# A change to a kernel

A Trainium2 kernel in Tile for eight cores. Each change is traced through the code before it is run; then its result is given, and at the end why.

## The inputs

From the reference program:

~~~python
D_MODEL = 2048
BATCH = 1
SEQ = 256
DEPTH = 1
HEAD_DIM = 128
N_MIX_HEADS = D_MODEL // HEAD_DIM
N_HEADS_A = 4
N_HEADS_B = 6
N_HEADS_C = 6
DILATED_PATTERNS = ((128, 1), (512, 4), (2048, 16))
C_HEADS_PER_PATTERN = N_HEADS_C // len(DILATED_PATTERNS)
OUT_WIDTH = (N_HEADS_A + N_HEADS_B + C_HEADS_PER_PATTERN) * HEAD_DIM
MOBA_BLOCK = 256
MOBA_TOPK = 3
MOBA_Q_CHUNK = 64
SB_Q_BLOCK = 128
ROPE_THETA = 10000.0
MEM_LEN = 256
CROSS_HEADS = 4
CROSS_HEAD_DIM = 128
D_FF = 4 * D_MODEL
RMS_EPS = 1e-6
NEG_INF = -1e30
kernel_name = "hybrid_moba_stickbreak_dilated_block"
_drawn_inputs = setup_float32
def setup_float32(seed: int = 0) -> dict:
    key = jax.random.key(0)
    ks = jax.random.split(key, 17)
    f32 = jnp.float32
    def nrm(k, shape, scale):
        return jax.random.normal(k, shape, f32) * scale
    def gain(k, shape):
        return 1.0 + 0.02 * jax.random.normal(k, shape, f32)
    cw = CROSS_HEADS * CROSS_HEAD_DIM
    return {
        "x": nrm(ks[0], (BATCH, SEQ, D_MODEL), 1.0),
        "mem": nrm(ks[1], (BATCH, MEM_LEN, D_MODEL), 1.0),
        "g_mix": gain(ks[2], (DEPTH, D_MODEL)),
        "w_in": nrm(ks[3], (DEPTH, D_MODEL, 3 * N_MIX_HEADS * HEAD_DIM), D_MODEL ** -0.5),
        "g_out_a": gain(ks[4], (DEPTH, N_HEADS_A * HEAD_DIM)),
        "g_out_b": gain(ks[5], (DEPTH, N_HEADS_B * HEAD_DIM)),
        "g_out_c": gain(ks[6], (DEPTH, C_HEADS_PER_PATTERN * HEAD_DIM)),
        "w_out": nrm(ks[7], (DEPTH, OUT_WIDTH, D_MODEL), OUT_WIDTH ** -0.5),
        "g_cross": gain(ks[8], (DEPTH, D_MODEL)),
        "g_mem": gain(ks[9], (D_MODEL,)),
        "w_cq": nrm(ks[10], (DEPTH, D_MODEL, cw), D_MODEL ** -0.5),
        "w_ckv": nrm(ks[11], (DEPTH, D_MODEL, 2 * cw), D_MODEL ** -0.5),
        "w_co": nrm(ks[12], (DEPTH, cw, D_MODEL), cw ** -0.5),
        "g_mlp": gain(ks[13], (DEPTH, D_MODEL)),
        "w_up": nrm(ks[14], (DEPTH, D_MODEL, D_FF), D_MODEL ** -0.5),
        "w_down": nrm(ks[15], (DEPTH, D_FF, D_MODEL), D_FF ** -0.5),
        "g_final": gain(ks[16], (D_MODEL,)),
    }
def setup_float32(seed=0):
    import zlib
    import numpy as np
    out = dict(_drawn_inputs(seed))
    spreads = {}
    factors = {'g_out_a': 6.711,
     'g_out_b': 5.355,
     'g_out_c': 8.0,
     'g_cross': 8.0,
     'g_mem': 8.0,
     'g_mlp': 10.331,
     'g_final': 8.506}
    for name, (base, spread) in spreads.items():
        noise = np.random.default_rng([zlib.crc32(name.encode()), seed]).standard_normal(out[name].shape)
        drawn = base * np.exp(spread * noise) if base else spread * noise
        out[name] = __import__('jax').numpy.asarray(drawn.astype(out[name].dtype))
    for name, factor in factors.items():
        out[name] = (out[name] * factor).astype(out[name].dtype)
    return out
def setup_inputs():
    return {k: jnp.asarray(v).astype(jnp.bfloat16) for k, v in setup_float32(0).items()}
~~~

## The kernel

This version passes the check below.

~~~python
import numpy as np
import ml_dtypes
from concourse import mybir
import concourse.bass as bass
BF = mybir.dt.bfloat16
F32 = mybir.dt.float32
HF = mybir.dt.float16
U16 = mybir.dt.uint16
AF = mybir.ActivationFunctionType
ALU = mybir.AluOpType
AX = mybir.AxisListType
G8 = [list(range(8))]
ALLC = ("core_a", "core_b", "hbm")
NEG = -1.0e30
EPS = 1e-6
def input_shard_spec():
    return {
        "w_out": (None, None, ALLC),
        "w_cq": (None, ALLC, None),
        "w_ckv": (None, None, ("core_a", "core_b")),
        "mem": (None, "hbm", None),
        "w_co": (None, None, ALLC),
        "w_up": (None, None, ALLC),
        "w_down": (None, ALLC, None),
        "g_cross": (None, ALLC),
        "g_mlp": (None, ALLC),
        "g_final": (ALLC,),
    }
def _tables():
    inv = 1.0 / (10000.0 ** (np.arange(0, 128, 2, dtype=np.float64) / 128))
    ang = np.arange(256, dtype=np.float64)[None, :] * inv[:, None]
    cos = np.concatenate([np.cos(ang)] * 2, 0).astype(np.float32)
    sin = np.concatenate([np.sin(ang)] * 2, 0).astype(np.float32)
    trig = np.zeros((8, 128, 512), np.float32)
    flags = np.zeros((8, 128, 4), np.float32)
    tab = np.zeros((8, 128, 1024), np.float32)
    q = np.arange(256)[:, None]
    k = np.arange(256)[None, :]
    d = q - k
    for c in range(8):
        isA, isB, isC = c < 2, 2 <= c < 5, c >= 5
        if isB:
            trig[c, :, 0:256] = 1.0
            ok = d > 0
        else:
            trig[c, :, 0:256] = cos
            trig[c, :, 256:512] = sin
            ok = d >= 0
            if c == 5:
                ok = ok & (d <= 128)
            if c == 6:
                ok = ok & (d % 4 == 0)
            if c == 7:
                ok = ok & (d % 16 == 0)
        m = np.where(ok, 0.0, NEG).astype(np.float32)
        mt = m.T
        tab[c, :, 0:128] = mt[0:128, 0:128]
        tab[c, :, 128:256] = m[0:128, 0:128]
        if isB:
            kk = np.arange(128)
            tab[c, :, 256:384] = -(kk[:, None] >= kk[None, :]).astype(np.float32)
            tab[c, :, 384:512] = -1.0
        tab[c, :, 512:640] = mt[0:128, 128:256]
        tab[c, :, 640:768] = mt[128:256, 128:256]
        tab[c, :, 768:1024] = m[128:256, :]
        flags[c, :, 0] = float(not isB)
        flags[c, :, 1] = float(isA)
        flags[c, :, 2] = 1.0 - float(isA)
        flags[c, :, 3] = float(isC)
    sel = np.zeros((8, 128, 23), np.float32)
    for c in range(8):
        sel[c, :, 21] = float(c < 4)
        sel[c, :, 22] = float(c >= 4)
        sel[c, :, 20] = (1.0 / 512 if c < 2 else 1.0 / 768) ** 0.5
    for c in range(5):
        for h in range(2):
            sel[c, :, 10 * h + 2 * c + h] = 1.0
    ident = np.eye(128, dtype=np.float32)
    rot = np.zeros((128, 128), np.float32)
    for i in range(64):
        rot[i + 64, i] = -1.0
        rot[i, i + 64] = 1.0
    cst = np.concatenate([ident, rot], 1)
    return trig, np.concatenate([flags, sel], 2), tab, cst
def kernel(tc, ins, outs):
    nc = tc.nc
    V, S, P, T, Q = nc.vector, nc.scalar, nc.gpsimd, nc.tensor, nc.sync
    trig_np, flags_np, tab_np, cst_np = _tables()
    trig_d = nc.inline_tensor(trig_np.astype(np.float16), name="trig_d")
    flags_d = nc.inline_tensor(flags_np, name="flags_d")
    tab_d = nc.inline_tensor(tab_np.astype(ml_dtypes.bfloat16), name="tab_d")
    cst_d = nc.inline_tensor(cst_np.astype(ml_dtypes.bfloat16), name="cst_d")
    ENG = mybir.EngineType
    with tc.sbuf_pool(name="sb", bufs=1) as sb, tc.psum_pool(name="ps", bufs=1) as pp, \
            tc.manual_schedule(engines={ENG.PE, ENG.Activation, ENG.DVE, ENG.Pool, ENG.SP}):
        def st(name, shape, dt=BF, tag=None):
            return sb.tile(shape, dt, name=name, tag=tag or name)
        def acc(name, shape=(128, 512), dt=F32):
            return pp.tile(list(shape), dt, name=name, tag="acc", bufs=6)
        def tps(name, shape, dt=F32):
            return pp.tile(list(shape), dt, name=name, tag="tp", bufs=2)
        def after(load, trigger):
            tc.add_manual_dep(load.ins, trigger.ins.name,
                              mybir.DependencyInfo(mybir.DependencyClass.Sync, mybir.DependencyReason.DATA),
                              reason="load behind an exchange")
        gr = st("gr", [16, 128])
        S.dma_start(out=gr[:], in_=ins["g_mix"][0].rearrange("(c p) -> c p", p=128))
        cst = st("cst", [128, 256])
        S.dma_start(out=cst[:], in_=cst_d[:, :])
        S.preload_act_table_set("natural_log_exp_and_others")
        ident, rot = cst[:, 0:128], cst[:, 128:256]
        xs = st("xs", [128, 2, 2048])
        def load_x(t):
            return [Q.dma_start(out=xs[:, t, k * 1024:(k + 1) * 1024],
                                in_=ins["x"][0, t * 128:(t + 1) * 128, k * 1024:(k + 1) * 1024]) for k in range(2)]
        load_x(0)
        pid = Q.partition_id()
        w_in = ins["w_in"][0].rearrange("(c p) e -> p c e", p=128)
        wq, wk, wv = st("wq", [128, 16, 256]), st("wk", [128, 16, 256]), st("wv", [128, 16, 256])
        def load_win(w, off):
            for i in range(4):
                Q.dma_start(out=w[:, 4 * i:4 * i + 4], in_=w_in[:, 4 * i:4 * i + 4, bass.ds(pid * 256 + off, 256)])
        load_win(wk, 2048)
        trig = st("trig", [128, 512], HF)
        Q.dma_start(out=trig[:], in_=trig_d.rearrange("c p f -> (c p) f")[bass.ds(pid * 128, 128), :])
        load_win(wq, 0)
        flags = st("flags", [128, 27], F32)
        Q.dma_start(out=flags[:], in_=flags_d.rearrange("c p f -> (c p) f")[bass.ds(pid * 128, 128), :])
        tab = st("tab", [128, 1024])
        def load_tab(k):
            return Q.dma_start(out=tab[:, k * 512:(k + 1) * 512],
                               in_=tab_d.rearrange("c p f -> (c p) f")[bass.ds(pid * 128, 128), k * 512:(k + 1) * 512])
        load_tab(0)
        load_x(1)
        load_win(wv, 4096)
        ms = st("ms", [128, 1, 2048])
        wo = st("wo", [128, 12, 256])
        w_out = ins["w_out"][0].rearrange("(c p) e -> p c e", p=128)
        w_ckv = ins["w_ckv"][0].rearrange("(c p) e -> p c e", p=128)
        wkv = st("wkv", [128, 16, 256])
        xc = st("xc", [128, 2, 256])
        gr2 = st("gr2", [32, 128])
        P.dma_start(out=gr2[0:4], in_=ins["g_out_a"][0].rearrange("(c p) -> c p", p=128))
        P.dma_start(out=gr2[4:10], in_=ins["g_out_b"][0].rearrange("(c p) -> c p", p=128))
        P.dma_start(out=gr2[10:12], in_=ins["g_out_c"][0].rearrange("(c p) -> c p", p=128))
        P.dma_start(out=gr2[12:14], in_=ins["g_cross"][0].rearrange("(c p) -> c p", p=128))
        P.dma_start(out=gr2[14:16], in_=ins["g_mlp"][0].rearrange("(c p) -> c p", p=128))
        P.dma_start(out=gr2[16:32], in_=ins["g_mem"].rearrange("(c p) -> c p", p=128))
        zero = st("zero", [128, 512])
        V.memset(zero[:], 0.0)
        wrm = tps("wrm", [128, 512])
        def warm(n):
            for _ in range(n):
                T.matmul(wrm[:], zero[:, 0:128], zero[:], start=True, stop=True)
        warm(8)
        cc1 = st("cc1", [128, 4], F32)
        V.memset(cc1[:, 0:1], EPS)
        V.memset(cc1[:, 1:2], 1.0)
        V.memset(cc1[:, 2:3], float(-0.5 * np.log(128.0)))
        epsc, onec, lsc = cc1[:, 0:1], cc1[:, 1:2], cc1[:, 2:3]
        ones = st("ones", [128, 128])
        V.memset(ones[:], 1.0)
        identh = st("identh", [128, 128], HF)
        def rstd(out, ss, n, bias=None):
            S.activation(out, ss, AF.Ln, bias=epsc, scale=1.0 / n)
            if bias is None:
                S.activation(out, out, AF.Exp, scale=-0.5)
            else:
                S.activation(out, out, AF.Exp, scale=-0.5, bias=bias)
        PCS = [(0, 0, 128), (0, 128, 128), (1, 0, 128), (1, 128, 96), (1, 224, 32)]
        XS = [4, 0, 0, 0, 0]
        E6 = [(0, 0, 256), (1, 0, 128), (1, 128, 96), (1, 224, 32)]
        ev0 = [st(f"ev0{t}", [128, 8, 2], F32) for t in range(2)]
        ev1 = [st(f"ev1{t}", [128, 8, 264], HF) for t in range(2)]
        ev2 = [st(f"ev2{t}", [128, 8, 66], HF) for t in range(2)]
        ev3 = [st(f"ev3{t}", [128, 8, 64], HF) for t in range(2)]
        ev4 = [st(f"ev4{t}", [128, 8, 256]) for t in range(2)]
        ev5 = [st(f"ev5{i}", [128, 8, n + XS[i]]) for i, (t, c0, n) in enumerate(PCS)]
        ev6 = [st(f"ev6{i}", [128, 8, n + (2 if c0 + n == 256 else 0)]) for i, (t, c0, n) in enumerate(E6)]
        ev7 = st("ev7", [128, 8, 128], HF)
        evs = (ev7, *ev0, *ev1, *ev2, *ev3, *ev4, *ev5, *ev6)
        with tc.collective(replica_groups=G8, shared_outs=[e[:] for e in evs], sems=len(evs)) as cc:
            sems = dict(zip([id(e) for e in evs], cc.sems))
            AG = "R p f -> S p R f"
            A2A = "R p S f -> S p R f"
            def xchg(dst, src, **kw):
                sem = sems[id(dst)]
                inc = cc.remote_dma_broadcast_einops(dst[:].bitcast(U16), src[:].bitcast(U16), remote_sem=sem, **kw)
                trig_ = cc.last_trigger
                cc.wait_inc(sem, inc, acquire=[dst[:]])
                return trig_
            gt = st("gt", [128, 48], F32)
            gmix, gmem, gout, gcr, gml = gt[:, 0:16], gt[:, 16:32], gt[:, 32:44], gt[:, 44:46], gt[:, 46:48]
            fS, fA, nfA, fC, fN, fH0, fH1 = (flags[:, i:i + 1] for i in (0, 1, 2, 3, 24, 25, 26))
            junk = st("junk", [128, 512])
            junkv = st("junkv", [128, 512])
            def turn_pe(src, t, dg, g):
                tp = acc("tpx", (128, 4, 128))
                for c in range(4):
                    c2 = g * 4 + c
                    T.matmul(tp[:, c], src[:, t, c2 * 128:(c2 + 1) * 128], dg[:], start=(c == 0), stop=True, skip_group_check=True)
                return tp
            def turn_out(tp, dst, gains, t, g, on_act):
                if gains is None:
                    o = dst[:, g * 4:g * 4 + 4, t * 128:(t + 1) * 128]
                    S.activation(o, tp[:], AF.Copy) if on_act else V.tensor_copy(o, tp[:])
                elif on_act:
                    for c in range(4):
                        S.activation(dst[:, g * 4 + c, t * 128:(t + 1) * 128], tp[:, c], AF.Copy, scale=gains[:, g * 4 + c:g * 4 + c + 1])
                else:
                    V.tensor_tensor(dst[:, g * 4:g * 4 + 4, t * 128:(t + 1) * 128], tp[:],
                                    gains[:, g * 4:g * 4 + 4].unsqueeze(2).to_broadcast([128, 4, 128]), ALU.mult)
            def sq_part(src, t, k, ssq):
                o = k * 1024
                S.activation(junk[:, 0:512], src[:, t, o:o + 512], AF.Square, accum_out=ssq[:, 4 * t + 2 * k:4 * t + 2 * k + 1])
                V.scalar_tensor_tensor(junkv[:, 0:512], src[:, t, o + 512:o + 1024], 1.0, src[:, t, o + 512:o + 1024], ALU.mult, ALU.mult,
                                       accum_out=ssq[:, 4 * t + 2 * k + 1:4 * t + 2 * k + 2])
            ssx = st("ssx", [128, 8], F32)
            rx = st("rx", [128, 2], F32)
            hT = st("hT", [128, 16, 256], HF)
            dgx = [st(f"dgx{t}", [128, 128], HF) for t in range(2)]
            def xscale(t):
                V.tensor_reduce(rx[:, t:t + 1], ssx[:, 4 * t:4 * t + 4], AX.X, ALU.add)
                rstd(rx[:, t:t + 1], rx[:, t:t + 1], 2048.0)
                V.tensor_scalar(dgx[t][:], ident, rx[:, t:t + 1], None, ALU.mult)
            gp = tps("gp", [128, 16], BF)
            T.transpose(gp[:], gr[:], ident[0:16, 0:16])
            sq_part(xs, 0, 0, ssx)
            sq_part(xs, 0, 1, ssx)
            V.tensor_copy(gt[:, 0:16], gp[:])
            warm(5)
            xscale(0)
            tp0 = [turn_pe(xs, 0, dgx[0], g) for g in range(4)]
            for g in range(4):
                turn_out(tp0[g], hT, gmix, 0, g, g == 1)
            V.tensor_copy(identh[:], ident)
            gp1 = tps("gp1", [128, 32], BF)
            T.transpose(gp1[:], gr2[:], ident[0:32, 0:32])
            V.tensor_copy(gt[:, 32:48], gp1[:, 0:16])
            V.tensor_copy(gt[:, 16:32], gp1[:, 16:32])
            kps = {}
            def projk(t, cs):
                if 0 in cs:
                    kps[t] = acc(f"kps{t}", (128, 2, 128))
                for c in cs:
                    for h in range(2):
                        T.matmul(kps[t][:, h], wk[:, c, h * 128:(h + 1) * 128], hT[:, c, t * 128:(t + 1) * 128],
                                 start=(c == 0 and h == 0), stop=(c == 15), skip_group_check=True)
            projk(0, range(16))
            ssm = st("ssm", [128, 4], F32)
            rm = st("rm", [128, 1], F32)
            dgme = st("dgme", [128, 128], HF)
            def rope_mul(pt, nm, a, n, tt=None):
                if tt is None:
                    tt = []
                b = 256 * len(tt)
                tt.append(st(f"t{len(tt)}{nm}", [128, 2, n], HF))
                V.tensor_tensor(tt[-1][:], pt[:], trig[:, b + a:b + a + n].unsqueeze(1).to_broadcast([128, 2, n]), ALU.mult)
                return tt if len(tt) == 2 else rope_mul(pt, nm, a, n, tt)
            def rope_sum(tt, nm, n, scale):
                rp = tps(f"rp{nm}", [128, 2, n])
                T.matmul(rp[:], ident, tt[0][:], start=True, stop=False)
                T.matmul(rp[:], rot, tt[1][:], start=False, stop=True)
                r = st(f"{nm}r", [128, 2, n], HF)
                S.activation(r[:], rp[:], AF.Copy, scale=scale)
                return r
            memT = st("memT", [128, 16, 128], HF, tag="xs")
            qps = {}
            def projq(t, cs):
                if 0 in cs:
                    qps[t] = acc(f"qps{t}", (128, 2, 128))
                for c in cs:
                    for h in range(2):
                        T.matmul(qps[t][:, h], wq[:, c, h * 128:(h + 1) * 128], hT[:, c, t * 128:(t + 1) * 128],
                                 start=(c == 0 and h == 0), stop=(c == 15), skip_group_check=True)
            vps = {}
            vv = st("vv", [128, 2, 2, 128], HF)
            def projv(t, cs):
                if 0 in cs:
                    vps[t] = acc(f"vps{t}", (128, 2, 128))
                for c in cs:
                    T.matmul(vps[t][:], hT[:, c, t * 128:(t + 1) * 128], wv[:, c], start=(c == 0), stop=(c == 15))
            gsel, gown = st("gsel", [128, 2, 10], F32), st("gown", [128, 2], F32)
            def gains():
                V.tensor_tensor(gsel[:], flags[:, 4:24].rearrange("p (h j) -> p h j", h=2),
                                gout[:, 0:10].unsqueeze(1).to_broadcast([128, 2, 10]), ALU.mult)
                V.tensor_reduce(gown[:], gsel[:], AX.X, ALU.add)
                V.tensor_scalar(gown[:], gown[:], fC, None, ALU.add)
            kt = rope_mul(kps[0], "k0", 0, 128)
            projq(0, range(0, 8))
            kr = [rope_sum(kt, "k0", 128, 1.0), None]
            projq(0, range(8, 16))
            qt0 = rope_mul(qps[0], "q0", 0, 128)
            warm(2)
            qr = [rope_sum(qt0, "q0", 128, float(128 ** -0.5)), None]
            sq_part(xs, 1, 0, ssx)
            NB = [128, 256]
            maskT, maskQ = [tab[:, 0:128], tab[:, 512:768]], [tab[:, 128:256], tab[:, 768:1024]]
            negU, negO = tab[:, 256:384], tab[:, 384:512]
            mnb = [st(f"mnb{t}", [128, 2]) for t in range(2)]
            m4 = [st(f"m4{t}", [128, 2], F32) for t in range(2)]
            zc = [st(f"zc{t}", [128, 2, NB[t]], F32) for t in range(2)]
            sp = [st(f"sp{t}", [128, 2, NB[t]], HF) for t in range(2)]
            pT = [st(f"pT{t}", [128, 2, NB[t]], HF) for t in range(2)]
            dgm = [st(f"dgm{t}", [128, 2, 128]) for t in range(2)]
            cfac = [st(f"cfac{t}", [128, 2], F32) for t in range(2)]
            mmin = [st(f"mmin{t}", [128, 2], F32) for t in range(2)]
            sc = [st(f"sc{t}", [128, 2], F32) for t in range(2)]
            pe1 = [st(f"pe1{t}", [128, 264], HF) for t in range(2)]
            os_ = [st(f"os{t}", [128, 2, 128], HF) for t in range(2)]
            sT, sq, lp = [None, None], [None, None], [None, None]
            PS = {}
            def att_sT(t):
                n = NB[t]
                sT[t] = acc(f"sT{t}", (128, 2, n))
                T.matmul(sT[t][:], ident, maskT[t].unsqueeze(1).to_broadcast([128, 2, n]), start=True, stop=False, skip_group_check=True)
                for h in range(2):
                    for b in range(t + 1):
                        T.matmul(sT[t][:, h, b * 128:(b + 1) * 128], kr[b][:, h], qr[t][:, h], start=False,
                                 stop=(h == 1 and b == t), skip_group_check=True)
                V.tensor_scalar(zc[t][:], sT[t][:], 40.0, None, ALU.min)
            def att_se(t):
                S.activation(zc[t][:], zc[t][:], AF.Exp)
            def att_sl(t):
                S.activation(zc[t][:], zc[t][:], AF.Ln, bias=onec)
            def att_sq(t):
                n = NB[t]
                sq[t] = acc(f"sq{t}", (128, 2, n))
                T.matmul(sq[t][:], ident, maskQ[t].unsqueeze(1).to_broadcast([128, 2, n]), start=True, stop=False, skip_group_check=True)
                for h in range(2):
                    for b in range(t + 1):
                        T.matmul(sq[t][:, h, b * 128:(b + 1) * 128], qr[t][:, h], kr[b][:, h], start=False, stop=(h == 1 and b == t), skip_group_check=True)
                pay = V.tensor_reduce(mnb[t][:], sq[t][:], AX.X, ALU.max, negate=True)
                V.tensor_scalar(m4[t][:], mnb[t][:], fS, None, ALU.mult)
                xchg(ev0[t], m4[t], repeat=AG)
                V.tensor_tensor(dgm[t][:], ident.unsqueeze(1).to_broadcast([128, 2, 128]), m4[t][:].unsqueeze(2).to_broadcast([128, 2, 128]), ALU.mult)
                return pay
            def att_sp(t):
                V.scalar_tensor_tensor(sp[t][:], sT[t][:], 60000.0, zc[t][:], ALU.min, ALU.max)
            def att_p(t):
                for b in range(t + 1):
                    T.matmul(sT[t][:, :, b * 128:(b + 1) * 128], ones[:], dgm[t][:], start=False, stop=False, skip_group_check=True)
                T.matmul(sT[t][:], negU, sp[t][:], start=False, stop=(t == 0), skip_group_check=True)
                if t:
                    T.matmul(sT[t][:, :, 0:128], negO, sp[t][:, :, 128:256], start=False, stop=True, skip_group_check=True)
                S.activation(pT[t][:], sT[t][:], AF.Exp)
            def att_v(t):
                S.activation(vv[:, t], vps[t][:], AF.Copy)
            def att_o1(t):
                V.tensor_reduce(mmin[t][:], ev0[t][:, 5:8].rearrange("p r h -> p h r"), AX.X, ALU.min)
                V.tensor_tensor(mmin[t][:], mmin[t][:], m4[t][:], ALU.subtract)
                S.activation(cfac[t][:], mmin[t][:], AF.Exp, scale=fC)
            def att_o2(t):
                lp[t] = tps(f"lp{t}", [128, 2])
                for h in range(2):
                    for b in range(t + 1):
                        T.matmul(lp[t][:, h:h + 1], pT[t][:, h, b * 128:(b + 1) * 128], ones[:, 0:1], start=(h == 0 and b == 0), stop=(b == t), skip_group_check=True)
                o = PS["o", t] = acc(f"o{t}", (128, 2, 128))
                for h in range(2):
                    for b in range(t + 1):
                        T.matmul(o[:, h], pT[t][:, h, b * 128:(b + 1) * 128], vv[:, b, h], start=(h == 0 and b == 0), stop=(b == t), skip_group_check=True)
                pes = pe1[t][:, 256:264].bitcast(F32)
                V.tensor_scalar(sc[t][:], lp[t][:], fA, nfA, ALU.mult, ALU.add)
                V.reciprocal(sc[t][:], sc[t][:])
                V.tensor_tensor(sc[t][:], sc[t][:], cfac[t][:], ALU.mult)
                V.tensor_tensor(pes[:, 2:4], lp[t][:], cfac[t][:], ALU.mult)
            def att_o3(t):
                V.tensor_tensor(os_[t][:], PS["o", t][:], sc[t][:].unsqueeze(2).to_broadcast([128, 2, 128]), ALU.mult)
            def att_send(t):
                pes = pe1[t][:, 256:264].bitcast(F32)
                tp = tps("tpo", [128, 2, 128], HF)
                for h in range(2):
                    T.transpose(tp[:, h], os_[t][:, h], identh[:])
                for h in range(2):
                    S.activation(junk[:, 0:128], os_[t][:, h], AF.Square, scale=fN, accum_out=pes[:, h:h + 1])
                pay = V.tensor_tensor(pe1[t][:, 0:256].rearrange("p (h q) -> p h q", h=2), tp[:],
                                      gown[:].unsqueeze(2).to_broadcast([128, 2, 128]), ALU.mult)
                xchg(ev1[t], pe1[t], repeat=AG)
                return pay
            att_sT(0)
            att_se(0)
            att_sl(0)
            t00 = att_sq(0)
            for i in range(3):
                after(Q.dma_start(out=wo[:, 4 * i:4 * i + 4], in_=w_out[:, 4 * i:4 * i + 4]), t00)
            for k in range(2):
                after(Q.dma_start(out=ms[:, 0, k * 1024:(k + 1) * 1024], in_=ins["mem"][0][:, k * 1024:(k + 1) * 1024]), t00)
            projv(0, range(0, 12))
            att_sp(0)
            sq_part(xs, 1, 1, ssx)
            att_p(0)
            projv(0, range(12, 16))
            gains()
            att_v(0)
            att_o1(0)
            att_o2(0)
            V.tensor_reduce(rx[:, 1:2], ssx[:, 4:8], AX.X, ALU.add)
            rstd(rx[:, 1:2], rx[:, 1:2], 2048.0)
            att_o3(0)
            V.tensor_scalar(dgx[1][:], ident, rx[:, 1:2], None, ALU.mult)
            t10 = att_send(0)
            tp1 = [turn_pe(xs, 1, dgx[1], g) for g in range(4)]
            wcq = st("wcq", [128, 2, 512])
            wco = st("wco", [128, 4, 256])
            wup = st("wup", [128, 16, 1024])
            w_up = ins["w_up"][0].rearrange("(c p) e -> p c e", p=128)
            def load_up(a, b, trigger):
                for c in range(a, b):
                    after(Q.dma_start(out=wup[:, c], in_=w_up[:, c]), trigger)
            def load_cq(trigger):
                after(Q.dma_start(out=wcq[:], in_=ins["w_cq"][0].rearrange("(c p) e -> p c e", p=128)), trigger)
            def load_co(trigger):
                after(Q.dma_start(out=wco[:], in_=ins["w_co"][0].rearrange("(c p) e -> p c e", p=128)), trigger)
            kc, vc, vT = st("kc", [128, 256], HF), st("vc", [128, 256], HF), st("vT", [128, 256], HF)
            pe7 = st("pe7", [128, 8, 128], HF)
            kvt = st("kvt", [128, 256], HF)
            def kvproj(cs):
                if 0 in cs:
                    PS["kv"] = [acc(f"kvp{h}", (128, 128)) for h in range(2)]
                for c in cs:
                    for h in range(2):
                        T.matmul(PS["kv"][h][:], wkv[:, c, h * 128:(h + 1) * 128], memT[:, c], start=(c == 0), stop=(c == 15))
            def kvsend():
                pv = pe7[:].rearrange("p (a l b) t -> p a l b t", a=2, l=2)
                pay = None
                for h in range(2):
                    o, i_ = pv[:, :, h], PS["kv"][h][:].unsqueeze(1).unsqueeze(1).to_broadcast([128, 2, 2, 128])
                    pay = S.activation(o, i_, AF.Copy) if h else V.tensor_copy(o, i_)
                xchg(ev7, pe7, rearrange=A2A)
                return pay
            def kvpick():
                V.tensor_scalar(kvt[:], ev7[:, 0:2].rearrange("p r t -> p (r t)"), fH0, None, ALU.mult)
                V.scalar_tensor_tensor(kc[:], ev7[:, 2:4].rearrange("p r t -> p (r t)"), fH1, kvt[:], ALU.mult, ALU.add)
                P.tensor_scalar(vt2[:, 0], ev7[:, 4:6].rearrange("p r t -> p (r t)"), fH0, None, ALU.mult)
                P.tensor_scalar(vt2[:, 1], ev7[:, 6:8].rearrange("p r t -> p (r t)"), fH1, None, ALU.mult)
                P.tensor_tensor(vT[:], vt2[:, 0], vt2[:, 1], ALU.add)
            vt2 = st("vt2", [128, 2, 256], HF)
            def vturn():
                vp = acc("vtp", (128, 2, 128), HF)
                for j in range(2):
                    T.transpose(vp[:, j], vT[:, j * 128:(j + 1) * 128], identh[:])
                S.activation(vc[:], vp[:].rearrange("p t d -> p (t d)"), AF.Copy)
            Lr = [st(f"Lr{t}", [128, 2], F32) for t in range(2)]
            tl = [st(f"tl{t}", [128, 2], F32) for t in range(2)]
            ss = [st(f"ss{t}", [128, 3], F32) for t in range(2)]
            p16 = [st(f"p16{t}", [128, 3, 256], HF) for t in range(2)]
            x1g = [st(f"x1g{t}", [128, 2, 128], HF) for t in range(2)]
            x1m = [st(f"x1m{t}", [128, 2, 128], F32) for t in range(2)]
            xsq = [st(f"xsq{t}", [128, 2, 128]) for t in range(2)]
            x2 = [st(f"x2{t}", [128, 256], F32) for t in range(2)]
            pe2 = [st(f"pe2{t}", [128, 8, 66], HF) for t in range(2)]
            for t in range(2):
                V.memset(pe2[t][64:128, :, 64:66], 0.0)
            def op1(t):
                e = ev1[t]
                es = e[:, :, 256:264].bitcast(F32)
                mt, msq = (st(f"{n}{t}", [128, 2, 128], HF) for n in ("mix", "msq"))
                mf = mt[:].rearrange("p h t -> p (h t)")
                V.tensor_tensor(mf, e[:, 5, 0:256], e[:, 6, 0:256], ALU.add)
                V.tensor_tensor(mf, mf, e[:, 7, 0:256], ALU.add)
                S.activation(msq[:], mt[:], AF.Square, scale=1.0 / 16)
                PS["mg", t], PS["msq", t] = mt, msq
            def op1b(t):
                es = ev1[t][:, :, 256:264].bitcast(F32)
                V.tensor_reduce(Lr[t][:], es[:, 5:8, 2:4].rearrange("p r s -> p s r"), AX.X, ALU.add)
                V.reciprocal(Lr[t][:], Lr[t][:])
                V.tensor_reduce(ss[t][:, 0:1], es[:, 0:2, 0:2], AX.XY, ALU.add)
                V.tensor_reduce(ss[t][:, 1:2], es[:, 2:5, 0:2], AX.XY, ALU.add)
                rstd(ss[t][:, 0:2], ss[t][:, 0:2], 1.0)
            def op2(t, Rs):
                e = ev1[t]
                if 0 in Rs:
                    PS["pAB", t] = [acc(f"pAB{t}{i}", (128, 256)) for i in range(2)]
                pAB = PS["pAB", t]
                for R in Rs:
                    for h in range(2):
                        T.matmul(pAB[int(R > 1)][:], e[:, R, h * 128:(h + 1) * 128], wo[:, 2 * R + h],
                                 start=(R in (0, 2) and h == 0), stop=(h == 1 and R in (1, 4)))
            def op3a(t):
                pC = PS["pC", t] = acc(f"pC{t}", (128, 2, 256))
                for h in range(2):
                    T.matmul(pC[:, h], PS["mg", t][:, h], woc[:, h], start=(h == 0), stop=True, skip_group_check=True)
            def op3b(t):
                csp = PS["cs", t] = tps("cs", [128, 2])
                for h in range(2):
                    T.matmul(csp[:, h:h + 1], PS["msq", t][:, h], ones[:, 0:1], start=(h == 0), stop=True, skip_group_check=True)
            pcs = [st(f"pcs{t}", [128, 256], HF) for t in range(2)]
            def op4(t):
                S.activation(pcs[t][:], PS["pC", t][:, 0], AF.Copy, scale=Lr[t][:, 0:1])
                V.tensor_tensor(tl[t][:], Lr[t][:], PS["cs", t][:], ALU.mult)
                V.scalar_tensor_tensor(tl[t][:], tl[t][:], 1.0, Lr[t][:], ALU.mult, ALU.mult, accum_out=ss[t][:, 2:3])
                rstd(ss[t][:, 2:3], ss[t][:, 2:3], 1.0)
                V.scalar_tensor_tensor(pcs[t][:], PS["pC", t][:, 1], Lr[t][:, 1:2], pcs[t][:], ALU.mult, ALU.add)
            def op5(t):
                for i in range(2):
                    S.activation(p16[t][:, i], PS["pAB", t][i][:], AF.Copy, scale=ss[t][:, i:i + 1])
            def op6(t):
                V.tensor_scalar(p16[t][:, 2], pcs[t][:], ss[t][:, 2:3], None, ALU.mult)
            def x1a(t):
                x1T = PS["x1T", t] = acc(f"x1T{t}", (128, 2, 128))
                for i in (4, 0, 2, 1):
                    for j in range(2):
                        src = xc[:, t, j * 128:(j + 1) * 128] if i == 4 else p16[t][:, i, j * 128:(j + 1) * 128]
                        T.matmul(x1T[:, j], src, ident if i == 4 else identh[:], start=(i == 4 and j == 0), stop=(i == 1), skip_group_check=True)
                V.tensor_tensor(x1g[t][:], x1T[:], gcr.unsqueeze(2).to_broadcast([128, 2, 128]), ALU.mult)
            def x1s(t):
                S.activation(xsq[t][:], PS["x1T", t][:], AF.Square)
            def xsum(t):
                V.tensor_tensor(x2[t][:], xc[:, t], p16[t][:, 0], ALU.add)
                V.tensor_tensor(x2[t][:], x2[t][:], p16[t][:, 1], ALU.add)
                V.tensor_tensor(x2[t][:], x2[t][:], p16[t][:, 2], ALU.add)
            def x1b(t):
                qp = [acc(f"qp{t}{g}", (128, 2, 128)) for g in range(2)]
                for h in range(4):
                    for j in range(2):
                        T.matmul(qp[h // 2][:, h % 2], wcq[:, j, h * 128:(h + 1) * 128], x1g[t][:, j],
                                 start=(h % 2 == 0 and j == 0), stop=(j == 1), skip_group_check=True)
                s1p = tps("s1p", [64, 2])
                for u in range(2):
                    for j in range(2):
                        T.matmul(s1p[:, u:u + 1], xsq[t][:, j, u * 64:(u + 1) * 64], ones[:, 0:1], start=(u == 0 and j == 0), stop=(j == 1), skip_group_check=True)
                V.tensor_copy(pe2[t][:, 0:4, 0:64], qp[0][:].rearrange("p h (u q) -> p (h u) q", u=2))
                S.activation(pe2[t][:, 4:8, 0:64], qp[1][:].rearrange("p h (u q) -> p (h u) q", u=2), AF.Copy)
                pay = V.tensor_copy(pe2[t][0:64, :, 64:66].bitcast(F32).rearrange("p (h u) o -> p h (u o)", h=4),
                              s1p[:].unsqueeze(1).to_broadcast([64, 4, 2]))
                xchg(ev2[t], pe2[t], rearrange=A2A)
                return pay
            def x1c(t):
                V.tensor_tensor(x1m[t][:], PS["x1T", t][:], gml.unsqueeze(2).to_broadcast([128, 2, 128]), ALU.mult)
            r1 = [st(f"r1{t}", [64, 1], F32) for t in range(2)]
            nm = [st(f"nm{t}", [64, 1], F32) for t in range(2)]
            px = [st(f"px{t}", [64, 256], HF) for t in range(2)]
            lx = [st(f"lx{t}", [128, 64], F32) for t in range(2)]
            pxT = [st(f"pxT{t}", [128, 2, 64], HF) for t in range(2)]
            pe3 = [st(f"pe3{t}", [128, 64], HF) for t in range(2)]
            qc = [st(f"qc{t}", [128, 64], HF) for t in range(2)]
            def cr0(t):
                e = ev2[t]
                qs = tps("qs", [128, 64])
                for R in range(8):
                    T.matmul(qs[:], identh[:], e[:, R, 0:64], start=(R == 0), stop=(R == 7))
                V.tensor_copy(qc[t][:], qs[:])
                V.tensor_reduce(r1[t][:], e[0:64, :, 64:66].bitcast(F32).rearrange("p r o -> p (r o)"), AX.X, ALU.add)
                S.activation(r1[t][:], r1[t][:], AF.Ln, bias=epsc[0:64], scale=1.0 / 2048)
                S.activation(r1[t][:], r1[t][:], AF.Exp, scale=-0.5, bias=lsc[0:64])
            def cr1(t):
                e = ev2[t]
                sx = acc(f"sx{t}", (64, 256))
                T.matmul(sx[:], qc[t][:], kc[:], start=True, stop=True)
                V.reduce_max(nm[t][:], sx[:], axis=AX.X, negate=True)
                V.tensor_tensor(nm[t][:], nm[t][:], r1[t][:], ALU.mult)
                S.activation(px[t][:], sx[:], AF.Exp, bias=nm[t][:], scale=r1[t][:])
            def cr2(t):
                ptp = tps("ptp", [128, 2, 64], HF)
                for j in range(2):
                    T.transpose(ptp[:, j], px[t][:, j * 128:(j + 1) * 128], identh[0:64, 0:64])
                PS["ptp", t] = ptp
            def cr3a(t):
                V.tensor_copy(pxT[t][:], PS["ptp", t][:])
            def cr3(t):
                lb = acc(f"lb{t}", (128, 64))
                for j in range(2):
                    T.matmul(lb[:], ones[:], pxT[t][:, j], start=(j == 0), stop=(j == 1))
                ox = acc(f"ox{t}", (128, 64))
                for j in range(2):
                    T.matmul(ox[:], vc[:, j * 128:(j + 1) * 128], pxT[t][:, j], start=(j == 0), stop=(j == 1))
                V.reciprocal(lx[t][:], lb[:])
                pay = V.tensor_tensor(pe3[t][:], ox[:], lx[t][:], ALU.mult)
                xchg(ev3[t], pe3[t], repeat=AG)
                return pay
            def co(t):
                oT = ev3[t][:].rearrange("p (h u) q -> p h (u q)", h=4)
                x2p = [acc(f"x2p{t}{j}", (128, 128)) for j in range(2)]
                pe4 = st(f"pe4{t}", [128, 256])
                for j in range(2):
                    for h in range(4):
                        T.matmul(x2p[j][:], wco[:, h, j * 128:(j + 1) * 128], oT[:, h], start=(h == 0), stop=(h == 3))
                    pay = V.scalar_tensor_tensor(pe4[:, j * 128:(j + 1) * 128], x2p[j][:], gml[:, j:j + 1], x1m[t][:, j], ALU.mult, ALU.add)
                xchg(ev4[t], pe4, repeat=AG)
                return pay
            ss2 = st("ss2", [128, 2], F32)
            def resid(t):
                oT = ev3[t][:].rearrange("p (h u) q -> p h (u q)", h=4)
                x2q = acc(f"x2q{t}", (128, 256))
                for h in range(4):
                    T.matmul(x2q[:], oT[:, h], wco[:, h], start=(h == 0), stop=(h == 3))
                V.tensor_tensor(x2[t][:], x2[t][:], x2q[:], ALU.add)
                S.activation(junk[:, 0:256], x2[t][:], AF.Square, accum_out=ss2[:, t:t + 1])
            w_dn = ins["w_down"][0].rearrange("(c p) e -> p c e", p=128)
            wdn = []
            gfin = st("gfin", [128, 256])
            def load_down(a, b, gate=None):
                for k in range(a, b):
                    i = k // 2
                    if k % 2 == 0:
                        wdt[i] = st(f"wdn{i}", [128, 2, 2048], tag=("wk", "wq", "wv", "ms")[i])
                    ld = Q.dma_start(out=wdt[i][:, k % 2], in_=w_dn[:, k])
                    if gate is not None:
                        after(ld, gate)
                    wdn.append(wdt[i][:, k % 2])
            wdt = {}
            up = {}
            u2 = [st(f"u2{t}", [128, 8, 128]) for t in range(2)]
            def mlp_up(t, cs):
                if 0 in cs:
                    up[t] = [acc(f"up{t}{b}", (128, 4, 128)) for b in range(2)]
                for c in cs:
                    for f in range(8):
                        T.matmul(up[t][f // 4][:, f % 4], wup[:, c, f * 128:(f + 1) * 128], ev4[t][:, c // 2, (c % 2) * 128:(c % 2) * 128 + 128],
                                 start=(c == 0 and f % 4 == 0), stop=(c == 15), skip_group_check=True)
            def mlp_act(t):
                for b in range(2):
                    ur = st(f"ur{b}", [128, 4, 128], F32)
                    S.activation(ur[:], up[t][b][:], AF.Relu)
                    V.tensor_tensor(u2[t][:, 4 * b:4 * b + 4], ur[:], ur[:], ALU.mult)
            woc = st("woc", [128, 2, 256], HF)
            after(Q.dma_start(out=xc[:], in_=ins["x"][0].rearrange("(t p) d -> p t d", p=128)[:, :, bass.ds(pid * 256, 256)]), t10)
            load_cq(t10)
            for i in range(4):
                if i == 3:
                    after(load_tab(1), t10)
                after(Q.dma_start(out=wkv[:, 4 * i:4 * i + 4], in_=w_ckv[:, 4 * i:4 * i + 4]), t10)
            turn_out(tp1[0], hT, gmix, 1, 0, False)
            turn_out(tp1[1], hT, gmix, 1, 1, True)
            turn_out(tp1[2], hT, gmix, 1, 2, False)
            turn_out(tp1[3], hT, gmix, 1, 3, False)
            for k in range(3):
                S.activation(junk[:], ms[:, 0, k * 512:(k + 1) * 512], AF.Square, accum_out=ssm[:, k:k + 1])
            P.tensor_tensor(woc[:], wo[:, 10:12], gout[:, 10:12].unsqueeze(2).to_broadcast([128, 2, 256]), ALU.mult)
            projk(1, range(0, 16))
            op2(0, range(0, 2))
            op1(0)
            op1b(0)
            S.activation(junk[:], ms[:, 0, 1536:2048], AF.Square, accum_out=ssm[:, 3:4])
            op2(0, range(2, 3))
            kt = rope_mul(kps[1], "k1", 128, 128)
            op3a(0)
            op3b(0)
            projq(1, range(0, 6))
            op4(0)
            op2(0, range(3, 5))
            op5(0)
            op6(0)
            V.tensor_reduce(rm[:], ssm[:], AX.X, ALU.add)
            rstd(rm[:], rm[:], 2048.0)
            V.tensor_scalar(dgme[:], ident, rm[:], None, ALU.mult)
            kr[1] = rope_sum(kt, "k1", 128, 1.0)
            projq(1, range(6, 12))
            x1a(0)
            x1s(0)
            projq(1, range(12, 16))
            mt0 = turn_pe(ms, 0, dgme, 0)
            t20 = x1b(0)
            turn_out(mt0, memT, gmem, 0, 0, False)
            qt1 = rope_mul(qps[1], "q1", 128, 128)
            turn_out(turn_pe(ms, 0, dgme, 1), memT, gmem, 0, 1, True)
            turn_out(turn_pe(ms, 0, dgme, 2), memT, gmem, 0, 2, False)
            kvproj(range(0, 4))
            qr[1] = rope_sum(qt1, "q1", 128, float(128 ** -0.5))
            turn_out(turn_pe(ms, 0, dgme, 3), memT, gmem, 0, 3, True)
            kvproj(range(4, 12))
            att_sT(1)
            kvproj(range(12, 16))
            t7 = kvsend()
            att_se(1)
            t01 = att_sq(1)
            att_sl(1)
            att_sp(1)
            load_co(t7)
            load_up(0, 8, t7)
            att_o1(1)
            att_p(1)
            projv(1, range(0, 10))
            cr0(0)
            projv(1, range(10, 16))
            kvpick()
            att_v(1)
            cr1(0)
            att_o2(1)
            att_o3(1)
            warm(2)
            vturn()
            cr2(0)
            cr3a(0)
            t11 = att_send(1)
            t30 = cr3(0)
            load_up(8, 11, t30)
            warm(6)
            x1c(0)
            xsum(0)
            op2(1, range(0, 1))
            op1(1)
            op1b(1)
            t40 = co(0)
            load_up(11, 14, t40)
            op3a(1)
            op3b(1)
            op4(1)
            op2(1, range(1, 5))
            op5(1)
            op6(1)
            x1a(1)
            x1s(1)
            t21 = x1b(1)
            x1c(1)
            load_up(14, 16, t21)
            mlp_up(0, range(0, 2))
            cr0(1)
            mlp_up(0, range(2, 3))
            cr1(1)
            resid(0)
            mlp_up(0, range(3, 5))
            cr2(1)
            cr3a(1)
            mlp_up(0, range(5, 6))
            t31 = cr3(1)
            load_down(0, 1, t31)
            mlp_up(0, range(6, 9))
            t41 = co(1)
            load_down(1, 8, t41)
            Q.dma_start(out=gfin[:], in_=ins["g_final"][:].partition_broadcast(128))
            mlp_up(0, range(9, 13))
            xsum(1)
            resid(1)
            mlp_up(0, range(13, 16))
            mlp_act(0)
            mlp_up(1, range(0, 16))
            mlp_act(1)
            r2s = st("r2s", [128, 2], F32)
            x3 = st("x3", [128, 2, 256], F32)
            pe5 = [st(f"pe5{i}", [128, 8, n + XS[i]]) for i, (t, c0, n) in enumerate(PCS)]
            pe6 = [st(f"pe6{i}", [128, n + (2 if c0 + n == 256 else 0)]) for i, (t, c0, n) in enumerate(E6)]
            s3 = st("s3", [128, 2, 5], F32)
            V.memset(s3[:], 0.0)
            V.tensor_copy(pe5[0][:, :, 128:132].bitcast(F32), ss2[:].unsqueeze(1).to_broadcast([128, 8, 2]))
            rf = st("rf", [128, 2], F32)
            ot = [st(f"ot{t}", [128, 8, 256], tag=("hT", "xs")[t]) for t in range(2)]
            yps = {}
            def down(i, fs=range(8)):
                t, c0, n = PCS[i]
                if 0 in fs:
                    yps[i] = [acc(f"yp{i}{g}", (128, 4, n)) for g in range(2)]
                for f in fs:
                    wr = wdn[f].rearrange("p (S e) -> p S e", S=8)[:, :, c0:c0 + n]
                    for g in range(2):
                        T.matmul(yps[i][g][:], u2[t][:, f], wr[:, g * 4:(g + 1) * 4], start=(f == 0), stop=(f == 7))
                if 7 in fs:
                    V.tensor_copy(pe5[i][:, 0:4, 0:n], yps[i][0][:])
                    S.activation(pe5[i][:, 4:8, 0:n], yps[i][1][:], AF.Copy)
                    xchg(ev5[i], pe5[i], rearrange=A2A)
            def gather(i):
                t, c0, n = PCS[i]
                ysum = tps(f"ysum{i}", [128, n])
                e = ev5[i]
                for R in range(8):
                    T.matmul(ysum[:], ident, e[:, R, 0:n], start=(R == 0), stop=(R == 7))
                if i == 0:
                    V.tensor_reduce(r2s[:], e[:, :, n:n + 4].bitcast(F32).rearrange("p r o -> p o r"), AX.X, ALU.add)
                    V.tensor_scalar(r2s[:], r2s[:], 1.0 / 2048, EPS, ALU.mult, ALU.add)
                    V.reciprocal(r2s[:], r2s[:])
                sl = slice(c0, c0 + n)
                V.scalar_tensor_tensor(x3[:, t, sl], ysum[:], r2s[:, t:t + 1], x2[t][:, sl], ALU.mult, ALU.add)
                S.activation(junk[:, 0:n], x3[:, t, sl], AF.Square, accum_out=s3[:, t, i:i + 1])
                k = [k for k, (t_, a, m) in enumerate(E6) if t_ == t and a <= c0 < a + m][0]
                a, m = E6[k][1:]
                pay = V.tensor_tensor(pe6[k][:, c0 - a:c0 - a + n], x3[:, t, sl], gfin[:, sl], ALU.mult)
                if c0 + n == 256:
                    V.tensor_reduce(pe6[k][:, m:m + 2].bitcast(F32), s3[:, t], AX.X, ALU.add)
                if c0 + n == a + m:
                    xchg(ev6[k], pe6[k], repeat=AG)
                return pay
            def finish(t, trigger=None):
                es = [(e, c0, n) for e, (t_, c0, n) in zip(ev6, E6) if t_ == t]
                e, c0, n = es[-1]
                V.tensor_reduce(rf[:, t:t + 1], e[:, :, n:n + 2].bitcast(F32).rearrange("p r o -> p (r o)"), AX.X, ALU.add)
                rstd(rf[:, t:t + 1], rf[:, t:t + 1], 2048.0)
                hs = (0, 8) if t == 0 else (0, 4, 8)
                for a, b in zip(hs, hs[1:]):
                    m = (a + 3 * b) // 4
                    for e, c0, n in es:
                        V.tensor_scalar(ot[t][:, a:m, c0:c0 + n], e[:, a:m, 0:n], rf[:, t:t + 1], None, ALU.mult)
                        S.activation(ot[t][:, m:b, c0:c0 + n], e[:, m:b, 0:n], AF.Copy, scale=rf[:, t:t + 1])
                    if t:
                        store(t, a, b)
            def store(t, a, b):
                return Q.dma_start(out=outs[0][0, t * 128:(t + 1) * 128, a * 256:b * 256], in_=ot[t][:, a:b].rearrange("p r e -> p (r e)"))
            down(0)
            down(1)
            gather(0)
            down(2, range(0, 4))
            gather(1)
            down(2, range(4, 8))
            finish(0)
            down(3)
            gather(2)
            down(4)
            gather(3)
            tr6 = gather(4)
            after(store(0, 0, 8), tr6)
            finish(1)
~~~

## The check

Each version is built for the chip and then run in the instruction-level simulator with its race detector on. The run must end, and the outputs must be finite and agree with the reference within bounds. A version can fail by a data race, a semaphore race, a deadlock, NaN or inf, wrong values, a read of memory that it has not written, or a refusal by the build. The simulator fills memory that was never written with NaN and refuses most reads of bytes that still belong to an earlier tile. Tile gives a tile its slot at its first write; tiles of one tag take their slots in the order in which the code first writes them, while other ready work may be reordered; a deadlock over slots is found when the kernel is built.

## Change 1, to the kernel above

~~~diff
--- before.py
+++ after.py
@@ -381,10 +381,10 @@
             att_se(0)
             att_sl(0)
             t00 = att_sq(0)
+            for k in range(2):
+                after(Q.dma_start(out=ms[:, 0, k * 1024:(k + 1) * 1024], in_=ins["mem"][0][:, k * 1024:(k + 1) * 1024]), t00)
             for i in range(3):
                 after(Q.dma_start(out=wo[:, 4 * i:4 * i + 4], in_=w_out[:, 4 * i:4 * i + 4]), t00)
-            for k in range(2):
-                after(Q.dma_start(out=ms[:, 0, k * 1024:(k + 1) * 1024], in_=ins["mem"][0][:, k * 1024:(k + 1) * 1024]), t00)
             projv(0, range(0, 12))
             att_sp(0)
             sq_part(xs, 1, 1, ssx)
@@ -620,79 +620,83 @@
                 if i == 3:
                     after(load_tab(1), t10)
                 after(Q.dma_start(out=wkv[:, 4 * i:4 * i + 4], in_=w_ckv[:, 4 * i:4 * i + 4]), t10)
-            turn_out(tp1[0], hT, gmix, 1, 0, False)
-            turn_out(tp1[1], hT, gmix, 1, 1, True)
-            turn_out(tp1[2], hT, gmix, 1, 2, False)
-            turn_out(tp1[3], hT, gmix, 1, 3, False)
-            for k in range(3):
+            def sq_act(k):
                 S.activation(junk[:], ms[:, 0, k * 512:(k + 1) * 512], AF.Square, accum_out=ssm[:, k:k + 1])
+            for k in range(2):
+                sq_act(k)
+            turn_out(tp1[3], hT, gmix, 1, 3, True)
+            for g in range(3):
+                turn_out(tp1[g], hT, gmix, 1, g, False)
+            sq_act(3)
+            V.scalar_tensor_tensor(junkv[:, 0:512], ms[:, 0, 1024:1536], 1.0, ms[:, 0, 1024:1536], ALU.mult, ALU.mult, accum_out=ssm[:, 2:3])
             P.tensor_tensor(woc[:], wo[:, 10:12], gout[:, 10:12].unsqueeze(2).to_broadcast([128, 2, 256]), ALU.mult)
-            projk(1, range(0, 16))
+            projk(1, range(0, 10))
             op2(0, range(0, 2))
             op1(0)
             op1b(0)
-            S.activation(junk[:], ms[:, 0, 1536:2048], AF.Square, accum_out=ssm[:, 3:4])
-            op2(0, range(2, 3))
-            kt = rope_mul(kps[1], "k1", 128, 128)
-            op3a(0)
-            op3b(0)
-            projq(1, range(0, 6))
-            op4(0)
-            op2(0, range(3, 5))
-            op5(0)
-            op6(0)
             V.tensor_reduce(rm[:], ssm[:], AX.X, ALU.add)
             rstd(rm[:], rm[:], 2048.0)
+            projk(1, range(10, 14))
+            op3a(0)
+            op2(0, range(2, 3))
+            op3b(0)
+            op2(0, range(3, 5))
+            projk(1, range(14, 16))
+            op4(0)
+            op5(0)
             V.tensor_scalar(dgme[:], ident, rm[:], None, ALU.mult)
+            op6(0)
+            mt0 = turn_pe(ms, 0, dgme, 0)
+            mt1 = turn_pe(ms, 0, dgme, 1)
+            projq(1, range(0, 4))
+            x1a(0)
+            turn_out(mt1, memT, gmem, 0, 1, True)
+            turn_out(mt0, memT, gmem, 0, 0, False)
+            x1s(0)
+            mt2 = turn_pe(ms, 0, dgme, 2)
+            kvproj(range(0, 4))
+            t20 = x1b(0)
+            turn_out(mt2, memT, gmem, 0, 2, False)
+            turn_out(turn_pe(ms, 0, dgme, 3), memT, gmem, 0, 3, True)
+            kvproj(range(4, 16))
+            t7 = kvsend()
+            load_co(t7)
+            load_up(0, 2, t7)
+            kt = rope_mul(kps[1], "k1", 128, 128)
+            projq(1, range(4, 16))
             kr[1] = rope_sum(kt, "k1", 128, 1.0)
-            projq(1, range(6, 12))
-            x1a(0)
-            x1s(0)
-            projq(1, range(12, 16))
-            mt0 = turn_pe(ms, 0, dgme, 0)
-            t20 = x1b(0)
-            turn_out(mt0, memT, gmem, 0, 0, False)
             qt1 = rope_mul(qps[1], "q1", 128, 128)
-            turn_out(turn_pe(ms, 0, dgme, 1), memT, gmem, 0, 1, True)
-            turn_out(turn_pe(ms, 0, dgme, 2), memT, gmem, 0, 2, False)
-            kvproj(range(0, 4))
+            cr0(0)
+            kvpick()
+            cr1(0)
             qr[1] = rope_sum(qt1, "q1", 128, float(128 ** -0.5))
-            turn_out(turn_pe(ms, 0, dgme, 3), memT, gmem, 0, 3, True)
-            kvproj(range(4, 12))
             att_sT(1)
-            kvproj(range(12, 16))
-            t7 = kvsend()
+            vturn()
+            cr2(0)
+            cr3a(0)
+            t30 = cr3(0)
+            load_up(2, 4, t30)
             att_se(1)
             t01 = att_sq(1)
             att_sl(1)
+            projv(1, range(0, 8))
             att_sp(1)
-            load_co(t7)
-            load_up(0, 8, t7)
+            x1c(0)
+            t40 = co(0)
+            load_up(4, 10, t40)
+            projv(1, range(8, 16))
             att_o1(1)
             att_p(1)
-            projv(1, range(0, 10))
-            cr0(0)
-            projv(1, range(10, 16))
-            kvpick()
             att_v(1)
-            cr1(0)
             att_o2(1)
             att_o3(1)
-            warm(2)
-            vturn()
-            cr2(0)
-            cr3a(0)
             t11 = att_send(1)
-            t30 = cr3(0)
-            load_up(8, 11, t30)
-            warm(6)
-            x1c(0)
             xsum(0)
+            load_up(10, 14, t11)
+            mlp_up(0, range(0, 4))
             op2(1, range(0, 1))
             op1(1)
             op1b(1)
-            t40 = co(0)
-            load_up(11, 14, t40)
             op3a(1)
             op3b(1)
             op4(1)
@@ -704,15 +708,13 @@
             t21 = x1b(1)
             x1c(1)
             load_up(14, 16, t21)
-            mlp_up(0, range(0, 2))
+            mlp_up(0, range(4, 5))
             cr0(1)
-            mlp_up(0, range(2, 3))
             cr1(1)
             resid(0)
-            mlp_up(0, range(3, 5))
+            mlp_up(0, range(5, 6))
             cr2(1)
             cr3a(1)
-            mlp_up(0, range(5, 6))
             t31 = cr3(1)
             load_down(0, 1, t31)
             mlp_up(0, range(6, 9))
~~~

### Trace

1. The diff, in order.
 - Hunk 1: the two `ms` loads move ahead of the three `wo` loads on SP, all still `after(..., t00)`.
 - Hunk 2a: `sq_act` computes `ssm` columns 0, 1 and 3 on ACT. Column 2 becomes a DVE `scalar_tensor_tensor` into `junkv`. The `turn_out(tp1[..])` order and engines change.
 - Hunk 2b: `projk(1)` is split 10/4/2 around `op2(0)`, `op3a(0)`, `op3b(0)`. The `rm` reduction moves up.
 - Hunk 2c: `mt0`, `mt1`, `projq(1, 0..4)`, `x1a(0)`, `mt2`, `kvproj(0..4)` and `x1b(0)` are re-interleaved. All are PSUM tag `acc`, `bufs=6`.
 - Hunk 2d: `kvproj(4..16)` and `kvsend` come before `rope_mul(kps[1], ...)`. Cross attention for t=0 moves ahead of mixing attention for t=1.
 - Hunk 2e: the `load_up` ranges, `mlp_up(0)` ranges and `warm` calls change.
 - Hunk 3: `mlp_up(0)` is split 0..4, 4..5, 5..6, then 6..9.

2. Hunk 1. `ms` is read by `sq_act`, and `wo` by `woc` and `op2`. Each read names the loaded tile, so Tile orders it. Both sets keep the trigger `t00`, already issued by `att_sq(0)`. This closes.

3. `ssm` coverage: `sq_act(0)`, `sq_act(1)` and `sq_act(3)` write 0, 1, 3, and the DVE line writes `ssm[:, 2:3]` from `ms[:, 0, 1024:1536]`, which is block 2. All four columns exist before `V.tensor_reduce(rm[:], ssm[:], ...)`. The DVE instruction reads `ms` twice from SBUF, both from partition 0, so both inputs start in one quadrant. `junkv` has 512 columns. Legal and written.

4. `turn_out(tp1[3], ..., True)` takes the ACT branch with per-chunk `scale=gains[...]`; groups 0, 1, 2 go to DVE. All 16 chunks of `hT` at t=1 are written before `projk(1, 0..10)` reads them. The four `tp1` tiles have all their readers here, so their `acc` slots can be released.

5. `projk(1)`: 0..10, 10..14, 14..16 cover 0..15, and `if 0 in cs` allocates `kps[1]` once. `op2(0)` takes R = 0,1, then 2, then 3,4; its starts fall at R=0 and R=2 in separate tiles. `rm` precedes `dgme`, which precedes `mt0`. These close. Because `kps[1]` is now read only by the later `kt = rope_mul(kps[1], ...)`, the number of live `acc` tiles must be counted.

6. Count of live `acc` tiles, in code order, against `bufs=6`.
 - `projk(1, 0..10)`: kps1 → 1.
 - `op2(0, 0..2)`: first write of pAB00 → 2.
 - `op3a(0)`: pC0 → 3.
 - `op2(0, 2..3)`: pAB01 → 4.
 - `op4(0)` ends pC0 and `op5(0)` ends both pAB tiles → 1 (kps1).
 - `mt0`, `mt1` → 3.
 - `projq(1, 0..4)`: qps1 → 4.
 - `x1a(0)`: x1T0 → 5.
 - `turn_out(mt1)`, `turn_out(mt0)` → 3 (kps1, qps1, x1T0).
 - `mt2` → 4.
 - `kvproj(0..4)`: `PS["kv"] = [acc(...) for h in range(2)]` → 6.
 - `x1b(0)`: `qp = [acc(...) for g in range(2)]` wants a seventh slot, then an eighth.

7. Can any of the six be finished before the first `qp[0]` matmul?
 - kps1: its readers are the two multiplies of `rope_mul(kps[1], "k1", ...)`, written after `kvsend()` and `load_up(0, 2, t7)`.
 - qps1: `projq(1, 4..16)` must still accumulate on it, later on PE; its reader `rope_mul(qps[1], ...)` is later still.
 - x1T0: `x1a` and `x1s` read it, but `x1c(0)` reads `PS["x1T", t]` again, far below, after `cr3(0)`.
 - kvp0 and kvp1: `kvproj(4..16)` is still to run on PE after `x1b(0)`, and `kvsend` reads them after that.
 - mt2: its only reader is `turn_out(mt2, memT, gmem, 0, 2, False)`, on the line after `x1b(0)`.
 So no slot is free at `qp00` in code order.

8. Does an engine other than PE still reach a releasing line? The context is `tc.manual_schedule(engines={PE, Activation, DVE, Pool, SP})`, which names every engine, so each engine's stream is taken as the written one. On DVE the next instruction after `turn_out(mt0)` is `V.tensor_copy(pe2[t][:, 0:4, 0:64], qp[0]...)` in `x1b(0)`, which needs the `qp[0]` matmuls. `turn_out(mt2)` and the `rope_mul` of kps1 stand behind it on the same DVE stream. On ACT, `x1s(0)` runs, then the copy of `qp[1]` waits as well. On PE, `qp[0]`'s first matmul waits for a slot and holds back `kvproj(4..16)`. The cycle: PE waits for the release of mt2 or kps1, that release waits for DVE, and DVE waits for PE's `qp[0]`.

9. Could reordering save it? If DVE were free to take `turn_out(mt2)` and the two kps1 multiplies early, both are ready (`kps1` is complete, `trig` is loaded) and exactly two slots would appear. That would feed `qp0` and `qp1`. The manual schedule over DVE is what speaks against this; the builder's own reordering code is not printed, so a small doubt remains.

10. Is the slot count itself right? The earlier text held this span within six: there `rope_mul(kps[1], ...)` preceded `x1a(0)`, and `kvproj` began after `x1b(0)` and `rope_mul(qps[1], ...)`. At its `x1b(0)` the live tiles were qps1, x1T0, mt0 and two qp, five in all. The new text delays kps1 and adds kvp0 and kvp1: eight. Sharing is not possible either: a PSUM tile is padded to whole banks, here one for each tile, and 6 `acc` plus 2 `tp` already use all 8 banks that the Trainium skill's PSUM page gives.

11. The rest, briefly. `kvproj` 0..4 needs memT chunks 0..3 from `mt0`, written before it; 4..16 follows the other `turn_out` calls. `load_up` 0..2, 2..4, 4..10, 10..14, 14..16 covers 16 chunks, and `mlp_up(0, 0..4)` reads chunks issued earlier. `mlp_up(0)` runs 0..4, 4..5, 5..6, 6..9 without a gap. Later, `up0` takes 2, with pAB 2 and pC1 at 5; `x1b(1)` has up 2, x1T1 and qp 2, also 5. `vT` and `vc` are written by `kvpick` and `vturn` before `cr3(0)`. Nothing further fails there.

12. Weighing. The eight-tile demand at `x1b(0)` against six `acc` slots is met first and depends only on the written order, which `manual_schedule` fixes for all engines. No data race or value fault comes ahead of it. The forecast is a slot deadlock found at build, with PE at `qp00` and DVE at the copy of `qp[0]`.

Verdict before the run: it deadlocks (chance of passing: 8 in 100).

### Result

The version deadlocked.

~~~text
concourse.bass_interp.DeadlockException: Deadlock detected!
Tile qp00_648 (needed by I-650, InstMatmult from kernel.py::516) is waiting for a slot of tag 'acc' of pool 'ps' (bufs=6); all of that tag's slots are held by kps1_523, kvp0_638, kvp1_639, qps1_608, tpx_633, x1T0_617.
If the tiles on a line above must be live at the same time, raise bufs= for their tag or give some of them another tag.
Core 0, ins I-651, InstMatmult from kernel.py::516 deadlocked waiting for instruction I-650, InstMatmult from kernel.py::516 to start in instruction I-651
Core 0, ins I-652, InstMatmult from kernel.py::516 deadlocked waiting for instruction I-651, InstMatmult from kernel.py::516 to start in instruction I-652
Core 0, ins I-656, InstMatmult from kernel.py::516 deadlocked waiting for instruction I-655, InstMatmult from kernels/tile_own_3
~~~

## Trying a fix

Steps 6 to 8 found this fault: `qp00_648` at I-650 is their seventh tile, and the six holders printed are their live set, with `tpx_633` being `mt2`. Two slots must be released before `x1b(0)`; `tpx` and `kps1` alone already have complete contents.

~~~diff
--- before.py
+++ after.py
@@ -656,6 +656,7 @@
             mt2 = turn_pe(ms, 0, dgme, 2)
             kvproj(range(0, 4))
+            turn_out(mt2, memT, gmem, 0, 2, False)
+            kt = rope_mul(kps[1], "k1", 128, 128)
             t20 = x1b(0)
-            turn_out(mt2, memT, gmem, 0, 2, False)
             turn_out(turn_pe(ms, 0, dgme, 3), memT, gmem, 0, 3, True)
             kvproj(range(4, 16))
@@ -663,5 +664,4 @@
             load_co(t7)
             load_up(0, 2, t7)
-            kt = rope_mul(kps[1], "k1", 128, 128)
             projq(1, range(4, 16))
             kr[1] = rope_sum(kt, "k1", 128, 1.0)
~~~

The DVE reads of `mt2` and `kps1` need only earlier matmuls, so both slots free. `qps1`, `x1T0`, two `kvp` and two `qp` then make exactly six. The last `turn_pe` waits only for a `qp` copy, and later counts stay at five or below. No tile is added, so space is unchanged. The remaining risk is a hidden race or late deadlock in the reordered exchanges, where recounting finds none. Chance of passing: 88 in 100.

The patched version passed the check.

The run confirms that the early release of `mt2` and `kps1` cures the deadlock; the patched version was not run on a chip. It keeps the early `kvproj(range(0, 4))`, but the first DVE copy in `x1b(0)`, and so the `ev2[0]` send, now stands behind that release. "`tpx` and `kps1` alone" is false: `x1T0` is complete too and lacks only `x1c(0)`, so moving that read is another possible mend. "Two slots must be released" is too strict as well: with one free slot `qp[0]` can be filled, its copy is next on DVE and reads only `qp[0]`, and the slot that the copy releases can serve `qp[1]`. Both points are read from the code; neither was run.

## Why change 1 failed

A PSUM tile keeps its `acc` slot until its last reader has run, and a tile written to its end still holds one while that reader is to come. With all engines under `tc.manual_schedule`, a release written behind an instruction of its own engine that waits on the blocked PE cannot arrive. Before the change, the early `kps1` multiplies and the late start of `kvproj` kept this stretch within six slots.

On a chip. The build stops while the instructions are being ordered, so no program exists and nothing reaches a chip.

The trace in hindsight. Steps 6 to 8 decided it, and their count of six live tiles and two more demands holds. Step 10's five live tiles for the original text also recounts. Step 1's "All are PSUM tag `acc`" overlooks `s1p` in `x1b(0)`, which has tag `tp`; the count of `acc` tiles is not touched by it.

Step 8 rested on the order of the DVE stream, and step 9 kept a doubt about reordering. The result settles it: no reordering freed a slot. Step 9 also named the two releases that the patched version puts first in the code. Step 11 gives no count for the stretch from `kvsend()` to `co(0)`; the patched version keeps that stretch apart from the moved multiplies, and ran through it. The trace named no second fault, and none showed.

To carry over. When a manually scheduled kernel is re-interleaved, count the tiles of each PSUM tag that still have a later reader or accumulation at every first write, and check that the reader that would free a slot does not stand behind the waiting instruction, on its own engine or through another engine that waits for it.
